# A change to a kernel

A Trainium2 kernel in raw Bass. Each change is traced through the code before it is run; then its result is given, and at the end why.

## The inputs

From the reference program:

~~~python
D_MODEL = 1024
BATCH = 1
SEQ = 256
DEPTH = 2
N_META = 16
N_A_LAYERS = DEPTH // 2
N_B_LAYERS = DEPTH - N_A_LAYERS
CONV_W = 3
N_HEADS = 8
QK_NOPE_DIM = 128
QK_ROPE_DIM = 64
V_DIM = 128
Q_RANK = 384
KV_RANK = 256
ROPE_THETA = 10000.0
Q_BLOCK = 128
N_GROUPS = 8
EXPERTS_PER_GROUP = 8
N_EXPERTS = N_GROUPS * EXPERTS_PER_GROUP
TOP_K_IN_GROUP = 2
D_EXPERT = 256
EXPERT_BLOCK = 128
NORM_EPS = 1e-6
MIX_WIDTH = 2 * D_MODEL
HEAD_DIM = 128
HGRN_WIDTH = MIX_WIDTH // 2
NSA_WIDTH = MIX_WIDTH - HGRN_WIDTH
HGRN_HEADS = HGRN_WIDTH // HEAD_DIM
NSA_HEADS = NSA_WIDTH // HEAD_DIM
NSA_KV_GROUPS = 2
NSA_HEADS_PER_GROUP = NSA_HEADS // NSA_KV_GROUPS
KV_WIDTH = NSA_KV_GROUPS * HEAD_DIM
N_BRANCHES = 3
HGRN_CHUNK = 64
CMP_BLOCK = 32
CMP_STRIDE = 16
SEL_BLOCK = 64
N_SELECT = 16
WINDOW = 512
ROPE_THETA_2 = 500000.0
ROT_DIM = HEAD_DIM // 4
FORCE_SCORE = 1e4
IN_COLS = sum(IN_SPLITS)
_drawn_inputs = setup_inputs
def setup_inputs(seed=0):
    out = dict(first_inputs(seed))
    for name, value in second_inputs(seed + 1).items():
        if name != "x":
            out[name + "_2"] = value
    return out
def setup_inputs(seed=0):
    import zlib
    import numpy as np
    out = dict(_drawn_inputs(seed))
    spreads = {}
    factors = {'kv_norm_g': 6.676,
     'ckv_norm_g': 6.503,
     'cq_norm_g': 8.0,
     'cmp_pos_k_2': 8.0,
     'cmp_b1_k_2': 64.0,
     'cmp_b1_v_2': 8.0}
    for name, (base, spread) in spreads.items():
        noise = np.random.default_rng([zlib.crc32(name.encode()), seed]).standard_normal(out[name].shape)
        drawn = base * np.exp(spread * noise) if base else spread * noise
        out[name] = __import__('jax').numpy.asarray(drawn.astype(out[name].dtype))
    for name, factor in factors.items():
        out[name] = (out[name] * factor).astype(out[name].dtype)
    return out
~~~

## The kernel

This version passes the check below. Parts that the changes do not touch are left out, as marked.

~~~python
from contextlib import ExitStack
import concourse.bass as bass
from concourse import mybir
F32 = mybir.dt.float32
BF16 = mybir.dt.bfloat16
F32R = mybir.dt.float32r
I32 = mybir.dt.int32
U32 = mybir.dt.uint32
ALU = mybir.AluOpType
ACT = mybir.ActivationFunctionType
AX = mybir.AxisListType.X
P = 128
D = 1024
DC = D // P
META = 16
SEQ = 256
T = META + SEQ
TT = 3
TP = TT * P
HEADS = 8
EPS = 1e-6
UNIT = 2048
RING = 6
PAIRS_OF_SLOTS = RING // 2
G = 8
EG = 8
NE = G * EG
QUADS = NE // 4
SLOT = 32
# ... lines 30 to 35 left out
NCMP = 15
# ... lines 37 to 40 left out
CONV_UNITS = 16
MLA_UNITS = 12
L2_UNITS = 42
FIRST_2 = CONV_UNITS + MLA_UNITS
ARENA = 28272
F_F, F_Q, F_NQ, F_KS, F_KW, F_KC, F_VC, F_HZ, F_NZ = 0, 8, 16, 24, 26, 28, 30, 32, 40
SPLITS = dict(hq=1024, hf=1024, hi=1024, hz=1024, nq=1024, kc=256, vc=256, ks=256, vs=256, kw=256, vw=256, ng=24, nz=1024)
def units_2():
    at, first = 0, {}
# ... lines 50 to 61 left out
U_HF, U_HI, U_KC, U_VC, U_KS, U_KW, U_NQ, U_VS, U_VW, U_NZ, U_HZ = 0, 8, 12, 13, 14, 15, 16, 20, 21, 22, 26
FIRST = [("unit", u) for u in range(U_HI)]
JOBS = [[("unit", U_HI), ("unit", U_HI + 1)],
        [("unit", U_KC), ("unit", U_HI + 2)],
        [("unit", U_VC), ("unit", U_HI + 3)],
        [("unit", U_KS), ("unit", U_NQ), ("c1", 0)],
# ... lines 68 to 74 stand in the diff
BEFORE_HEADS = [("unit", U_NZ), ("unit", U_HZ)]
IN_HEADS = [("unit", u) for u in (U_NZ + 1, U_HZ + 1, U_NZ + 2, U_HZ + 2, U_HZ + 3, U_NZ + 3)]
GATED = {1: (0, 1), 3: (2, 3), 4: (4,), 5: (5,)}
HGRN_AT = {1: 0, 2: 1, 4: 2, 5: 3}
MAKES = FIRST + [m for job in JOBS for m in job] + BEFORE_HEADS + IN_HEADS
def tiles_2():
    at, out = 0, {}
    for what, n in MAKES:
# ... lines 83 to 87 left out
    at, out = 0, {}
    for what, n in MAKES:
# ... lines 90 to 92 left out
FETCHED, LAST_FETCHED = fetched_2()
SPLIT_2 = [m[0] == "unit" for m in MAKES if m[0] in ("unit", "c1")] + [True] * 8
PLAN = [(n % PAIRS_OF_SLOTS, split, 16 * (n // PAIRS_OF_SLOTS + 1))
# ... lines 96 to 107 left out
    at, out = 0, {}
# ... lines 109 to 112 left out
CONST_AT, CONST_N = offsets(CONST)
# ... lines 114 to 118 left out
    def next(self, sem, k=1):
        self.seen[sem.name] = self.seen.get(sem.name, 0) + k
        self.eng.wait_ge(sem, self.seen[sem.name])
class Chain(Turns):
# ... lines 123 to 125 left out
    def link(self, ins, sem=None):
        sem = sem or self.sem
        ins.then_inc(sem, 1)
        self.next(sem)
def build(nc, h_in, consts_in, vecs_in, dense, experts, out):
    with ExitStack() as ctx:
# ... lines 132 to 140 left out
        consts = sb("consts", [P, CONST_N])
        vecs, vecs_parts = sb_both("vecs", [P, VEC_N])
        hT = sb("hT", [P, DC, T])
# ... lines 144 to 150 left out
        small = {n: sb(f"{n}_bf16", [P, P], BF16) for n in ("ident", "ones", "upper", "mask")}
# ... lines 152 to 155 left out
        at_flat = sb("at", [P, UNIT])
        b_at = at_flat[:, :].rearrange("p (k t) -> p k t", k=PAIRS)
        psum = ctx.enter_context(nc.psum_tensor("banks", [P, 8, 512], F32))
        flat = psum[:, :, :].rearrange("p b n -> p (b n)")
        def C(name):
            a, n = CONST_AT[name]
            return consts[:, a:a + n]
# ... lines 163 to 197 left out
        b2 = {n: sem(f"b2_{n}") for n in (
            "lb_d lb_e pj_done pj_copied ng_done gate_ready sig_done lin_ready ln_done lv_d lv_e lv_kq lv_mm lv_at "
            "av_done o_copied osq osum olog oroot o_h rope_done kp_ready crope_done cs_ready ce_done c1_exp c1_ready z_ready "
            "sc_done mx_ready e_done p_ready pt_done pta_copied ptb_copied pv_done o_n "
            "wo_done wo_copied x_new n_new oh_hi oh_lo on_hi on_lo at_zero g_hi").split()}
# ... lines 203 to 222 left out
        mo_xs, mo_st, mo_stw, mo_sw = a(DC, P), a(TT, 4, SLOT), a(TT, 4, SLOT), a(TP)
        mo_silu, mo_h, mo_ht, mo_y = a(2 * P), a(2 * P), a(2, P), a(D)
        mo_rank, mo_w, mo_tmp = a(TT, NE), a(TT, NE), a(TT, NE)
        r8 = [a(TT, 8) for _ in range(10)]
        r1 = [a(TT) for _ in range(10)]
# ... lines 228 to 261 left out
        b_at_0 = a.at
# ... lines 263 to 268 stand in the diff
        c1_parts = [x[:, HEADS * SEQ:HEADS * SEQ + P] for x in (hT[:, :, :].rearrange("p c t -> p (c t)"), x2_flat)]
# ... lines 270 to 272 left out
        b_lb, b_lbi, b_lbt, b_bl, n_gate = a(2, 8), a(2, 8), a(2, 8), a(8), a(2, 24)
# ... lines 274 to 276 left out
        b_ns = [p_parts[:, F_F:F_F + DC, :], n_parts]
        b_ohs = [p_parts[:, F_Q:F_Q + HEADS, :], p_parts[:, F_HZ:F_HZ + HEADS, :]]
# ... lines 279 to 283 left out
        n_kc, n_vc, n_crt = a(2, NCMP), a(2, P), a(2, NCMP)
# ... lines 285 to 290 left out
        def wide(v):
            return v.rearrange("p a b -> p (a b)")
        block = ctx.enter_context(nc.Block())
        @block.sync
        def _(sp):
# ... lines 296 to 299 left out
            for n, x in enumerate(tokens_in):
                sp.dma_start(wide(hT[:, :, :])[:, n * half:n * half + half], h_in[:, n * half:n * half + half]).then_inc(x, 16)
            free = [None] * RING
            n_dense = 0
            def load_dense(*uses):
                nonlocal n_dense
                for use in uses:
                    slot = PLAN[n_dense][0]
                    if free[PAIRS_OF_SLOTS + slot]:
                        sp.wait_ge(*free[PAIRS_OF_SLOTS + slot])
                    sp.dma_start(ring[:, slot, :], dense[n_dense]).then_inc(landed[slot], 16)
# ... lines 311 to 313 left out
            def experts_first(layer, units):
                for u in units:
                    slot = u if u < RING else u - RING
                    use = (free if u < RING else free_more)[slot]
                    if use:
                        sp.wait_ge(*use)
# ... lines 320 to 326 stand in the diff
                        sp.wait_ge(route["lg_done"], layer + 1)
# ... lines 328 to 386 left out
        def _(pe):
            t = Turns(pe)
            n_unit, n_tile, n_split = 0, 0, 0
            def mm(o, lhsT, rhs, k, n):
                return pe.matmul(o, lhsT, rhs, start=(k == 0), stop=(k == n - 1))
            def mm3(o, lhsT, rhs, k, n):
                pe.matmul(o, lhsT[0], rhs[0], start=(k == 0), stop=False)
                pe.matmul(o, lhsT[0], rhs[1], start=False, stop=False)
                return pe.matmul(o, lhsT[1], rhs[0], start=False, stop=(k == n - 1))
            def whole_unit(a, b):
                nonlocal n_unit
                (slot, _, count), n_unit = PLAN[n_unit], n_unit + 1
                pe.wait_ge(landed[slot], count)
# ... lines 400 to 408 left out
            def both(views, *index):
                return [x[(slice(None), *index)] for x in views]
            every = slice(None)
            def norm_sum(sq, n, w, bank):
                for c in range(n):
# ... lines 414 to 422 stand in the diff
                    yield
            def logits(layer, k):
                if k == 0:
                    pe.wait_ge(moe_sem[layer]["sw_ready"], 1)
                    mm(psum[:, 0, 0:TT * 73], C("ident"), mo_sw[:, 0:TT * 73], 0, 2)
                wr = V(f"wr{layer}").rearrange("p (k n) -> p k n", k=8)
                t.next(route["x_gain"])
                for i in range(TT):
                    pe.matmul(psum[:, 0, i * 72:i * 72 + 72], mo_n[:, k, i * P:i * P + P], wr[:, k, :],
                              start=False, stop=False)
                t.next(nrm_sq)
                for i in range(TT):
                    n = min(P, T - i * P)
                    m = pe.matmul(psum[0:n, 0, TT * 72 + i:TT * 72 + i + 1], squares[:, k, i * P:i * P + n], C("ones")[:, 0:1],
                                  start=False, stop=False)
                if k == 7:
                    m = mm(psum[:, 0, 0:TT * 73], C("ident"), mo_sw[:, 0:TT * 73], 1, 2)
                return m
# ... lines 441 to 455 left out
            def residual(layer, src, begin):
# ... lines 457 to 466 left out
                for u in range(1, 4):
                    w = unit(8, 256, begun=True)
                    for half in range(2):
# ... lines 470 to 472 left out
                        for k in range(8):
                            rest(half, k)
# ... lines 475 to 486 stand in the diff
                        w = unit(8, 256, begun=True)
                        if j == part == 0:
# ... lines 489 to 506 left out
            def moe(layer):
# ... lines 508 to 515 left out
                for i in range(TT + 1):
                    n = min(i, TT - 1) + 1
# ... lines 518 to 530 stand in the diff
                    pe.wait_ge(s["sw_ready"], i + 1)
                    for c in range(DC):
# ... lines 533 to 537 left out
                half = pe.value_load(n_iter[0:1, 2 + layer:3 + layer], min_val=QUADS // 2, max_val=QUADS * ROUNDS // 2)
                def quad(i, odd):
# ... lines 540 to 547 stand in the diff
                                          start=(k == 0), stop=(k == 7), tile_position=(0, 32 * e))
# ... lines 549 to 569 left out
                    quad(pair * 2 + 1, True)
# ... lines 571 to 576 stand in the diff
                    next(ready)
                    for c in range(2):
                        m = mm3(psum[:, c, 0:T], both(w, k, slice(c * P, c * P + P)), both(ml_kvs, k, every), k, 8)
# ... lines 580 to 595 left out
                mm(psum[:, 6, 0:T], C("rotm"), ml_kr, 0, 1).then_inc(ml["krot_done"], 1)
                n_out = 0
                def tile(n=4):
                    nonlocal n_out
                    if n_out >= n:
                        pe.wait_ge(ml["pj_copied"], n_out - n + 1)
                    n_out += 1
                    return 7 if n == 1 else (n_out - 1) % 4
# ... lines 604 to 666 left out
                for h in range(HEADS):
# ... lines 668 to 681 left out
                    if h == HEADS - 2:
                        pe.wait_ge(ml["pj_copied"], n_out)
# ... lines 684 to 696 left out
            def layer2(layer):
                nonlocal n_tile
# ... lines 699 to 704 stand in the diff
                    if fresh[k]:
                        t.next(x_lo)
                        fresh[k] = False
                def bank(only=None):
                    nonlocal n_tile
                    n_tile += 1
                    if only is None:
                        if n_tile > 4:
                            pe.wait_ge(b2["pj_copied"], n_tile - 4)
                        return (n_tile - 1 - first_tile) % 4
                    free = n_tile - (1 if only == 7 else 2)
                    pe.wait_ge(b2["pj_copied"], free)
                    return only
                def tile(u, half, only=None):
                    nonlocal w
                    if half == 0:
                        w = unit(8, 256, begun=True)
                    o = psum[:, bank(only), 0:SEQ]
                    cut = slice(half * P, half * P + P)
                    for k in range(8):
                        rest(half, k)
                        normed_2(k)
                        if UNITS_2[u][0] == "v":
                            m = mm3(o, both(b_ns, k, cut), both(w, k, every), k, 8)
                        else:
                            m = mm3(o, both(w, k, cut), both(b_ns, k, every), k, 8)
                    m.then_inc(b2["pj_done"], 1)
# ... lines 732 to 742 left out
                def make(what, n):
                    if what == "unit":
                        if n == FIRST[0][1]:
                            both_tiles(n)
                            return
                        tile(n, 0)
                        tile(n, 1)
                        return
                    if what == "rot":
                        pe.wait_ge(b2["pj_copied"], first_tile + MADE["unit", n])
                        src = b_p[0:32, UNITS_2[n][1]:UNITS_2[n][1] + 2, :]
                        m = mm(psum[0:32, bank(), :], C("rotn")[0:32, :], wide(src), 0, 1)
                    if what == "c1":
                        b = bank()
                        kv, part = n // 2, n % 2
                        if part == 0:
                            t.next(b2["kp_ready"])
                        v = whole_unit(16, P)
                        for k in range(16):
                            e = k % 4
                            m = pe.matmul(psum[SLOT * e:SLOT * e + 2 * NCMP, b, 0:P], wide(n_kp[kv][:, 16 * part + k]), v[:, k, :],
                                          start=(k < 4), stop=(k >= 12), tile_position=(0, SLOT * e))
                    if what == "c1sum":
                        o = psum[:, bank(), 0:2 * NCMP]
                        pe.wait_ge(b2["pj_copied"], first_tile + MADE["c1", 2 * n + 1])
                        for part in range(2):
                            m = mm(o, c1_parts[part], C("stack"), part, 2)
                    if what == "c2":
                        o = psum[:, bank(), :]
                        t.next(b2["c1_ready"])
                        if n == 0:
                            m = mm(o[:, 0:2 * NCMP], V(f"w2k{layer}"), wide(n_c1[0]), 0, 1)
                        else:
                            for g in range(2):
                                m = mm(o[0:NCMP, g * P:g * P + P], n_c1[1][:, g, :], V(f"w2v{layer}"), 0, 1)
                    if what == "crot":
                        o = psum[0:32, bank(), 0:2 * NCMP]
                        pe.wait_ge(b2["pj_copied"], first_tile + MADE["c2", 0])
                        m = mm(o, C("rotn")[0:32, :], wide(n_kc[0:32]), 0, 1)
                    m.then_inc(b2["pj_done"], 1)
                for m in FIRST[:4]:
# ... lines 784 to 794 stand in the diff
                    for m in JOBS[job]:
                        make(*m)
                    for part in range(2):
# ... lines 798 to 803 stand in the diff
                        for h in heads:
                            if job == 7:
                                m = mm(flat[:, 2048 + h * P:2048 + h * P + P], b_ke[:, h, 0:P], b_qe[:, h, P:SEQ], 0, 1)
# ... lines 807 to 811 left out
                def scores(h):
                    if h >= 2:
                        pe.wait_ge(b2["e_done"], HEADS * layer + h - 1)
                    for br, keys in ((0, F_KS), (1, F_KW)):
                        k = b_p[:, keys + h // 4, :]
                        for i, at, n in ((0, 0, P), (1, P, SEQ)):
                            b = 2 * (h % 2) + br
                            mm(psum[:, b, at:at + n], b_p[:, F_NQ + h, i * P:i * P + P], k[:, 0:n], 0, 2)
                            m = pe.matmul(psum[:, b, at + n - P:at + n], small["ident"][:, :], small["mask"][:, :], start=False, stop=True)
                    m.then_inc(b2["sc_done"], 1)
# ... lines 822 to 833 stand in the diff
                    v = [b_v[:, h // 2, i, (h % 2) * P:(h % 2) * P + P] for i in range(2)]
# ... lines 835 to 845 left out
                pe.wait_ge(b2["pj_copied"], n_tile)
# ... lines 847 to 905 left out
                        pe.wait_ge(b2["pj_copied"], n_tile)
# ... lines 907 to 938 left out
        def _(act):
# ... lines 940 to 949 left out
            def copy(o, i):
                return act.activation(o, i, ACT.Copy)
            to_split = [n for n, (_, split, _) in enumerate(PLAN) if split]
            def upper(last):
                while to_split and to_split[0] <= last:
                    slot, _, count = PLAN[to_split.pop(0)]
                    act.wait_ge(landed[slot], count)
                    copy(ring_parts[:, PAIRS_OF_SLOTS + slot, :], ring[:, slot, :]).then_inc(w_hi, 1)
# ... lines 958 to 987 left out
            def moe(layer):
# ... lines 989 to 999 left out
                for n in range(2):
                    act.wait_ge(route["dg_ready"], 2 * layer + n + 1)
                    act.activation(wide(r8[2 + 4 * n]), wide(r8[1 + 4 * n]), ACT.Exp).then_inc(route["exp_done"], 1)
                act.wait_ge(route["xr_done"], layer + 1)
                for i in range(TT):
# ... lines 1005 to 1012 stand in the diff
                with act.Fori(0, n) as i:
# ... lines 1014 to 1017 left out
                    copy(mo_sw[:, :], psum[:, 2, 0:TP]).then_inc(s["sw_ready"], 1)
                    act.wait_ge(s["used"], i * QU + 10)
                    copy(mo_y[:, 0:512], psum[:, 4, :]).then_inc(s["ya_ready"], 1)
# ... lines 1021 to 1028 left out
            def mla():
# ... lines 1030 to 1088 left out
                for h in range(HEADS):
                    t.next(ml["pt_done"])
                    pt, b = ml_pt[h % 2], 4 + h % 2
                    copy(pt[:, 0:2 * T - P], psum[:, b, 0:2 * T - P]).then_inc(ml["pt_copied"], 1)
                    n = T - 2 * P
                    copy(pt[0:n, 2 * T - P:2 * T - P + n], psum[0:n, b, 2 * T - P:2 * T - P + n]).then_inc(ml["pt_copied"], 1)
# ... lines 1095 to 1098 left out
                    if h == HEADS - 1:
                        upper(u + 10)
                    t.next(ml["pv_done"])
# ... lines 1102 to 1111 stand in the diff
                    n_tile += 1
                    if what == "unit":
                        kind, to = UNITS_2[n]
                        o = b_v[:, to, half, :] if kind == "v" else (b_ke if n < U_HF + 4 else b_p)[:, to + half, :]
                        m = copy(o, psum[:, b, 0:SEQ])
                    if what == "rot":
                        if n != U_KS:
                            t.next(b2["rope_done"])
                        m = copy(wide(n_rt[0:32]), psum[0:32, b, :])
                    if what == "c1":
                        for e in range(4):
                            rows = slice(SLOT * e, SLOT * e + 2 * NCMP)
                            m = copy(c1_parts[n % 2][rows, :], psum[rows, b, 0:P])
                    if what == "c1sum":
                        act.activation(wide(n_c1[n]), psum[:, b, 0:2 * NCMP], ACT.Identity, bias=V(f"b1{'kv'[n]}{layer}"))\
                           .then_inc(b2["pj_copied"], 1)
                        act.wait_ge(b2["pj_copied"], n_tile)
                        if n:
                            act.wait_ge(b2["c1_ready"], 2 * layer + 1)
                        act.activation(wide(n_ce), wide(n_c1[n]), ACT.Exp, scale=-1.0).then_inc(b2["c1_exp"], 1)
                        continue
                    if what == "c2":
                        if n == 0:
                            m = copy(wide(n_kc), psum[:, b, 0:2 * NCMP])
                        else:
                            m = copy(wide(n_vc[0:NCMP]), psum[0:NCMP, b, 0:2 * P])
                    if what == "crot":
                        m = copy(wide(n_crt[0:32]), psum[0:32, b, 0:2 * NCMP])
                    m.then_inc(b2["pj_copied"], 1)
            def layer2(layer):
# ... lines 1142 to 1146 left out
                for c in range(DC):
                    t.next(b2["n_new"])
                    copy(b_ns[0][:, c, :], b_n[:, c, :]).then_inc(x_hi, 1)
                if layer == 0:
                    t.next(nrm_sum)
                    act.activation(root_x, psum[:, 5, 0:SEQ], ACT.Sqrt, scale=1.0 / D, bias=eps[:, :]).then_inc(nrm_root, 1)
                    t.next(b2["lb_d"])
                    act.activation(wide(b_lbt), wide(b_lbt), ACT.Exp).then_inc(b2["lb_e"], 1)
                for m in FIRST[:4]:
                    land(*m, layer)
                f = wide(b_ke)
                act.wait_ge(b2["pj_copied"], LAYER_TILES * layer + 8)
# ... lines 1159 to 1167 stand in the diff
                    land(*m, layer)
                half_d = [b_d[:, part * D:part * D + D] for part in range(2)]
                for job in range(9):
                    if job < 8:
                        for x in half_d:
                            t.next(b2["lv_d"])
                            act.activation(x, x, ACT.Exp).then_inc(b2["lv_e"], 1)
# ... lines 1175 to 1177 left out
                def gate(units):
                    for _, u in units:
                        act.wait_ge(b2["pj_copied"], LAYER_TILES * layer + MADE["unit", u])
# ... lines 1181 to 1193 left out
                act.activation(wide(n_cs), wide(n_cs), ACT.Exp).then_inc(b2["ce_done"], 1)
# ... lines 1195 to 1197 left out
                copy(wide(b_ke), flat[:, 2048:4096]).then_inc(b2["o_copied"], 1)
# ... lines 1199 to 1201 left out
                act.activation(wide(b_qe), flat[:, 2048:4096], ACT.Ln, scale=1.0 / P, bias=eps[:, :]).then_inc(b2["olog"], 1)
                t.next(b2["olog"])
                act.activation(wide(b_qe), wide(b_qe), ACT.Exp, scale=-0.5).then_inc(b2["oroot"], 1)
                exps(1)
# ... lines 1206 to 1215 stand in the diff
                        land(*IN_HEADS[h], layer, halves=(1,), only=7)
                    if h == 0:
                        gate(BEFORE_HEADS)
                    if h >= len(IN_HEADS):
# ... lines 1220 to 1241 stand in the diff
            moe(1)
            t.next(nrm_sum)
            act.activation(root[:, 0:SEQ], psum[:, 2, 0:SEQ], ACT.Sqrt, scale=1.0 / D, bias=eps_2[:, :]).then_inc(nrm_root, 1)
# ... lines 1245 to 1247 left out
        def _(gp):
# ... lines 1249 to 1251 left out
            def split_unit(n):
                slot = PLAN[n][0]
                gp.wait_ge(w_hi, n + 1)
                for at in (slice(0, UNIT // 2), slice(UNIT // 2, UNIT)):
# ... lines 1256 to 1262 stand in the diff
                gp.tensor_copy(hi, gates).then_inc(b2["g_hi"], 1)
                t.next(b2["g_hi"])
                lower(V(f"wng{layer}", vecs_parts), gates, hi).then_inc(b2["g_hi"], 1)
                t.next(b2["g_hi"])
                if layer:
                    gp.wait_ge(b2["av_done"], layer)
                gp.memset(wide(b_at), 0.0).then_inc(b2["at_zero"], 1)
                for h in range(HEADS):
# ... lines 1271 to 1276 left out
                    lower(b_ons[1][:, h, :], b_p[:, F_NZ + h, :], b_ons[0][:, h, :]).then_inc(b2["on_lo"], 1)
# ... lines 1278 to 1294 left out
        def _(v):
# ... lines 1296 to 1298 left out
            def lower_units(last):
                nonlocal n_split
                while n_split < len(to_split) and to_split[n_split] <= last:
                    if to_split[n_split] in BY_POOL:
                        n_split += 1
                        v.wait_ge(w_ready, 2 * n_split)
                        continue
                    slot, n_split = PLAN[to_split[n_split]][0], n_split + 1
                    v.wait_ge(w_hi, n_split)
                    for at in (slice(0, UNIT // 2), slice(UNIT // 2, UNIT)):
                        v.tensor_tensor(ring_parts[:, slot, at], ring[:, slot, at], ring_parts[:, PAIRS_OF_SLOTS + slot, at],
                                        ALU.subtract).then_inc(w_ready, 1)
# ... lines 1311 to 1323 left out
            def tt(o, a, b, op, sem=None):
                t.link(v.tensor_tensor(o, a, b, op), sem)
            def ts(o, a, s1, op1, s2=None, op2=None, sem=None):
                t.link(v.tensor_scalar(o, a, s1, s2, op1, op2) if op2 else v.tensor_scalar(o, a, s1, None, op1), sem)
            def stt(o, a, s, b, op1, op2, sem=None):
                t.link(v.scalar_tensor_tensor(o, a, s, b, op1, op2), sem)
            def red(o, a, op, sem=None):
                t.link(v.tensor_reduce(o, a, AX, op), sem)
            def rep(a, n):
                return a.unsqueeze(len(a.shape)).to_broadcast([*a.shape, n])
            def rep_mid(a, n):
                return a.unsqueeze(1).to_broadcast([a.shape[0], n, a.shape[1]])
            def residual(layer):
                s = moe_sem[layer]
                gain = V(f"ffn{layer}")
                for c in range(DC):
# ... lines 1340 to 1346 left out
                    if c == 2:
                        v.memset(mo_y[:, 0:512], 0.0).then_inc(s["ya_ready"], 1)
# ... lines 1349 to 1356 stand in the diff
                t.link(v.memset(cv_z[:, 0:2], 0.0))
# ... lines 1358 to 1364 left out
                for j in range(4):
                    lower_units(3 * j + 3)
                    for half in range(2):
# ... lines 1368 to 1371 left out
                        ts(cv_t, cv_z[:, 0:T], cw[:, 0, c:c + 1], ALU.mult)
# ... lines 1373 to 1379 stand in the diff
                if layer == 0:
# ... lines 1381 to 1391 left out
                gmax, gsum, pg = r1[0], r1[1], r1[2]
# ... lines 1393 to 1396 left out
                part = flat_tmp.rearrange("p (t g e) -> p t g e", t=TT, g=G)
# ... lines 1398 to 1401 left out
                prob, one, two = r8[6], r8[7], r8[8]
# ... lines 1403 to 1410 left out
                def over_groups(o, src, sem=None):
                    tt(o.rearrange("p t (g e) -> p t g e", g=G), rep(grp, 8),
                       src.unsqueeze(2).to_broadcast([P, TT, G, 8]), ALU.mult, sem)
# ... lines 1414 to 1425 stand in the diff
                def slots(quad4, base):
                    which = rep(mo_rank[:, :, bass.ds(quad4, 4)], SLOT)
# ... lines 1428 to 1430 left out
                def add(i, c):
                    v.wait_ge(s["cmb_done"], i * DC + c + 1)
                    v.tensor_tensor(hT[:, c, :], hT[:, c, :], psum[:, 6 + c % 2, 0:T], ALU.add).then_inc(s["add_done"], 1)
# ... lines 1434 to 1439 left out
                t.link(v.tensor_copy(n_iter[:, 2 + layer:3 + layer], r_c))
# ... lines 1441 to 1446 stand in the diff
                    ts(g_both[:, :], g_both[:, :], EPS, ALU.add)
                    t.link(v.tensor_copy(g_squares, rep(g_both[:, :], P)), both_gains)
# ... lines 1449 to 1451 left out
                with v.Fori(0, n) as i:
                    v.wait_ge(s["st_ready"], i + 1)
# ... lines 1454 to 1460 stand in the diff
                    v.tensor_tensor(mo_h, mo_silu, psum[:, 3, 256:512], ALU.mult).then_inc(s["h_ready"], 1)
                    v.wait_ge(s["ht_done"], i + 1)
                    v.tensor_copy(wide(mo_ht), psum[:, 3, 0:256]).then_inc(s["ht_ready"], 1)
# ... lines 1464 to 1473 left out
            def rope(x, rot, cos, sin, tmp, sem=None):
                tt(tmp, rot, sin, ALU.mult)
                tt(x, x, cos, ALU.mult)
                tt(x, x, tmp, ALU.add, sem)
            def mla():
# ... lines 1479 to 1519 left out
                for h in range(HEADS):
                    if h + 1 < HEADS:
                        probs(h + 1)
                    if h + 2 < HEADS:
# ... lines 1524 to 1530 stand in the diff
                tt(b_bl, lg[:, 0], lg[:, 1], ALU.max)
                tt(b_lbt, lg, rep_mid(b_bl, 2), ALU.subtract, b2["lb_d"])
# ... lines 1533 to 1541 left out
            def both_norms():
# ... lines 1543 to 1545 left out
                for c in range(DC + 1):
                    if c < DC:
                        v.scalar_tensor_tensor(b_n[:, c, :], h[:, c, :], g_both[:, c:c + 1], root[:, 0:SEQ], ALU.mult, ALU.mult)\
                         .then_inc(b2["n_new"], 1)
                    if c:
# ... lines 1551 to 1556 stand in the diff
                    m = v.scalar_tensor_tensor(x2[:, c, :], h[:, c, :], V("fing")[:, c:c + 1], root_x, ALU.mult, ALU.mult)
                m.then_inc(b2["x_new"], DC)
# ... lines 1559 to 1561 left out
            def layer2(layer):
                made = LAYER_TILES * layer
                def landed_by(what, n):
                    v.wait_ge(b2["pj_copied"], made + MADE[what, n])
                at = FIRST_2 + L2_UNITS * layer
                if layer:
# ... lines 1568 to 1574 stand in the diff
                tt(b_g, b_g, rep(b_lbi[:, layer], SEQ), ALU.mult)
                lower_units(at + 6)
# ... lines 1577 to 1729 left out
                for h in range(HEADS):
# ... lines 1731 to 1738 left out
                    v.tensor_copy(pt[0:NCMP, 1, 3 * P:4 * P], psum[0:NCMP, 5, 3 * P:4 * P]).then_inc(b2["ptb_copied"], 1)
# ... lines 1740 to 1744 left out
                    if h + 2 < HEADS:
# ... lines 1746 to 1752 stand in the diff
                t.link(v.reciprocal(root[:, 0:SEQ], root[:, 0:SEQ]))
                gain = V(f"post{layer}")
                for c in range(DC + 1):
# ... lines 1756 to 1758 left out
                    if c:
# ... lines 1760 to 1765 stand in the diff
            mla()
# ... lines 1767 to 1790 left out
    def rotation(half, heads=1):
# ... lines 1792 to 1797 left out
    def tables(theta, dim, at, heads=1):
# ... lines 1799 to 1809 left out
def laid_out(x):
# ... lines 1811 to 1846 left out
        for what, n in MAKES:
# ... lines 1848 to 1856 left out
    both = np.stack([gate, up], axis=5).transpose(0, 1, 3, 4, 2, 5, 6).reshape(2, QUADS, 8, P, UNIT)
# ... lines 1858 to 1872 left out
~~~

## The check

Each version is built for the chip and then run in the instruction-level simulator with its race detector on. The run must end, and the outputs must be finite and agree with the reference within bounds. A version can fail by a data race, a semaphore race, a deadlock, NaN or inf, wrong values, a read of memory that it has not written, or a refusal by the build. The simulator fills memory that was never written with NaN and refuses most reads of bytes that still belong to an earlier tile.

## Change 1, to the kernel above

~~~diff
--- before.py
+++ after.py
@@ -68,7 +68,7 @@
         [("unit", U_NQ + 1), ("c1", 1), ("rot", U_KS), ("rot", U_NQ)],
         [("unit", U_NQ + 2), ("c1sum", 0), ("c1", 2), ("rot", U_NQ + 1)],
         [("unit", U_NQ + 3), ("unit", U_KW), ("c1", 3), ("rot", U_NQ + 2)],
-        [("c1sum", 1), ("rot", U_NQ + 3), ("unit", U_VS), ("rot", U_KW)],
+        [("unit", U_VS), ("c1sum", 1), ("rot", U_NQ + 3), ("rot", U_KW)],
         [("c2", 0), ("c2", 1), ("unit", U_VW), ("crot", 0)]]
 POSITIONS = {2: 0, 3: 1}
 SPLIT_AT = {0: (1, 1), 1: (1, 1), 2: (1, 1), 3: (1, 1), 4: (0, 1), 5: (0, 1), 6: (1, 1), 7: (0, 1)}
@@ -263,6 +263,7 @@
         b_n, b_p, b_v = a(DC, SEQ), a(48, SEQ), a(6, 2, SEQ)
         over = a.at
         b_g, b_k, b_b, b_ke, b_qe = (a(HEADS, SEQ) for _ in range(5))
+        gate_rows = b_qe[0:24, 0, :]
         n_rt = a(2, SEQ)
         n_c1, n_ce = [a(2, NCMP), a(2, NCMP)], a(2, NCMP)
         b_d = hT[:, :, :].rearrange("p c t -> p (c t)")[:, 0:HEADS * SEQ]
@@ -320,7 +321,7 @@
                     sp.dma_start(expert_slot(u), experts[layer, 0, u]).then_inc(moe_sem[layer][f"landed{u}"], 16)
             def load_experts(layer):
                 m = moe_sem[layer]
-                experts_first(layer, range(RING))
+                experts_first(layer, [u for slot in (1, 2, 0) for u in (slot, PAIRS_OF_SLOTS + slot)])
                 sp.wait_ge(pr_done, 8 * layer + 8)
                 for u in range(TWICE, QU):
                     if u == 10:
@@ -414,9 +415,9 @@
                     t.next(nrm_sq)
                     m = mm(psum[:, bank, 0:w], C("ones"), sq[:, c, :], c, n)
                 m.then_inc(nrm_sum, 1)
-            def keep_clock(bank, n):
+            def keep_clock(bank, n, wide_=512):
                 for _ in range(n):
-                    mm(psum[:, bank, :], C("ones"), consts[:, 0:512], 0, 1)
+                    mm(psum[:, bank, 0:wide_], C("ones"), consts[:, 0:wide_], 0, 1)
             def split(n):
                 for _ in range(n):
                     t.next(x_lo)
@@ -475,12 +476,13 @@
                             m = mm3(psum[:, RESIDUAL[layer][c % 4], 0:T], both(w, k, slice(half * P, half * P + P)),
                                     both(src, k, every), k, 8)
                         m.then_inc(pr_done, 1)
-                        logits(layer, c - 2)
-                logits(layer, DC - 2)
+                        for k in (0, 1) if c == 2 else (c - 1,):
+                            logits(layer, k)
                 logits(layer, DC - 1).then_inc(route["lg_done"], 1)
             def conv():
                 t.next(const_in, 32)
                 norm_sum(squares, DC, T, 7)
+                keep_clock(6, 12, 256)
                 ready = split(DC)
                 for j in range(4):
                     for part in range(3):
@@ -518,13 +520,15 @@
                     for j in range(n):
                         m = mm(psum[:, 7, i * NE:i * NE + NE], small["upper" if j == i else "ones"][:, :], chosen[:, j, :], j, n)
                 m.then_inc(route["rank_done"], 1)
+                keep_clock(0, 1)
                 pe.wait_ge(route["xr_ready"], layer + 1)
                 def prep(n):
                     pe.wait_ge(s["st_ready"], n)
                     for c in range(DC):
                         for i in range(TT):
                             m = mm(flat[:, c * P:c * P + P], mo_row[:, i, c * P:c * P + P], wide(mo_st[:, i]), i, TT)
-                    m.then_inc(s["prep_done"], 1)
+                        if c % 4 == 3:
+                            m.then_inc(s["prep_done"], 1)
                 def combine(i):
                     pe.wait_ge(s["ya_ready"], i + 1)
                     pe.wait_ge(s["yd_ready"], i + 1)
@@ -540,8 +544,9 @@
                     def weights(u):
                         pe.wait_ge(s[f"landed{u}"], i * 16 + 16)
                         return expert_slot(u, odd).rearrange("p (e n) -> p e n", e=4)
-                    pe.wait_ge(s["xs_ready"], i + 1)
                     for k in range(8):
+                        if k % 4 == 0:
+                            pe.wait_ge(s["xs_ready"], i * 2 + (k // 4 + 1))
                         w = weights(k)
                         for e in range(4):
                             m = pe.matmul(psum[32 * e:32 * e + 32, 3, :], mo_xs[:, k, 32 * e:32 * e + 32], w[:, e, :],
@@ -571,6 +576,7 @@
                 combine(half * 2)
             def mla():
                 norm_sum(squares, DC, T, 5)
+                keep_clock(6, 4)
                 ready = split(DC)
                 w = unit(8, 256)
                 for k in range(8):
@@ -699,6 +705,7 @@
                 first_tile = n_tile
                 if layer:
                     norm_sum(b_qe, DC, SEQ, 7)
+                    keep_clock(6, 4)
                 fresh = [True] * DC
                 w = None
                 def normed_2(k):
@@ -784,11 +791,16 @@
                     make(*m)
                 wng = [x.rearrange("p (k n) -> p k n", k=8) for x in (wng_hi[:, :], V(f"wng{layer}", vecs_parts))]
                 pe.wait_ge(b2["g_hi"], 2 * layer + 2)
+                for k in range(8):
+                    m = mm3(psum[0:24, 4, 0:SEQ], both(wng, k, every), both(b_ns, k, every), k, 8)
+                m.then_inc(b2["ng_done"], 1)
+                for m in FIRST[4:6]:
+                    make(*m)
+                t.next(b2["gate_ready"])
                 for i in range(2):
-                    for k in range(8):
-                        m = mm3(psum[:, 4, i * 24:i * 24 + 24], both(b_ns, k, slice(i * P, i * P + P)), both(wng, k, every), k, 8)
+                    m = pe.transpose(psum[:, 5, i * 24:i * 24 + 24], gate_rows[:, i * P:i * P + P], C("ident")[0:24, 0:24])
                 m.then_inc(b2["ng_done"], 1)
-                for m in FIRST[4:]:
+                for m in FIRST[6:]:
                     make(*m)
                 t.next(b2["gate_ready"])
                 for job in range(9):
@@ -798,6 +810,9 @@
                         heads = range(4 * part, 4 * part + 4)
                         if job:
                             pe.wait_ge(b2["lv_at"], 18 * layer + 2 * job - (part == 0 and job < 8))
+                        if job == 7 and part == 0:
+                            pe.wait_ge(b2["pj_copied"], n_tile - 3)
+                            keep_clock((n_tile - first_tile) % 4, 1)
                         if job < 8:
                             t.next(b2["lv_kq"])
                         keys, queries = (b_ke, b_qe) if job < 8 else (b_k, b_p[:, F_Q:F_Q + HEADS])
@@ -822,12 +837,14 @@
                 t.next(b2["rope_done"], 6)
                 t.next(b2["crope_done"])
                 pe.wait_ge(b2["pj_copied"], n_tile)
-                for i in range(2):
+                def compressed_scores(i):
                     for h in range(HEADS):
-                        m = mm(psum[:, i, 3 * P + h * NCMP:3 * P + (h + 1) * NCMP], b_p[:, F_NQ + h, i * P:i * P + P],
-                               n_kc[:, h // 4, :], 0, 1)
+                        mm(psum[:, i, 3 * P + h * NCMP:3 * P + (h + 1) * NCMP], b_p[:, F_NQ + h, i * P:i * P + P],
+                           n_kc[:, h // 4, :], 0, 1)
+                compressed_scores(0)
+                tile(BEFORE_HEADS[0][1], 0, 2)
+                compressed_scores(1)
                 scores(0)
-                tile(BEFORE_HEADS[0][1], 0, 2)
                 tile(BEFORE_HEADS[0][1], 1, 3)
                 t.next(b2["lv_at"], 18)
                 for h in range(HEADS):
@@ -1005,8 +1022,9 @@
                     m = act.activation(mo_row[:, i, :], flat[:, 512 + i * D:512 + i * D + D], ACT.Copy, scale=r_t[:, i:i + 1])
                 m.then_inc(route["xr_ready"], 1)
                 def tokens(n):
-                    act.wait_ge(s["prep_done"], n)
-                    copy(wide(mo_xs), flat[:, 0:D]).then_inc(s["xs_ready"], 1)
+                    for half in range(2):
+                        act.wait_ge(s["prep_done"], n * 2 + (half - 1))
+                        copy(wide(mo_xs[:, 4 * half:4 * half + 4, :]), flat[:, half * 512:half * 512 + 512]).then_inc(s["xs_ready"], 1)
                 tokens(1)
                 act.wait_ge(route["iter_ready"], layer + 1)
                 n = act.value_load(n_iter[0:1, layer:layer + 1], min_val=QUADS, max_val=QUADS * ROUNDS)
@@ -1102,10 +1120,12 @@
                     copy(ml_os[0][:, h, :], psum[:, 6, 0:T])
                     copy(ml_o[:, h, :], psum[:, 6, 0:T]).then_inc(ml["o_ready"], 1)
             n_tile = 0
-            def land(what, n, layer, halves=(0, 1), only=None):
+            def upper_ahead(what, n, layer):
+                upper(FIRST_2 + L2_UNITS * layer + FETCHED[what, n] + 2)
+            def land(what, n, layer, halves=(0, 1), only=None, ahead=True):
                 nonlocal n_tile
-                if what in ("unit", "c1") and 0 in halves:
-                    upper(FIRST_2 + L2_UNITS * layer + FETCHED[what, n] + 2)
+                if what in ("unit", "c1") and 0 in halves and ahead:
+                    upper_ahead(what, n, layer)
                 for half in halves if what == "unit" else (0,):
                     b = (n_tile - LAYER_TILES * layer) % 4 if only is None else only
                     t.next(b2["pj_done"])
@@ -1159,9 +1179,11 @@
                 act.activation(wide(b_g), f, ACT.Sigmoid)
                 act.activation(wide(b_k), f, ACT.Sigmoid, scale=-1.0).then_inc(b2["sig_done"], 1)
                 t.next(b2["ng_done"])
-                act.activation(wide(n_gate), psum[:, 4, 0:48], ACT.Sigmoid).then_inc(b2["gate_ready"], 1)
+                act.activation(gate_rows, psum[0:24, 4, 0:SEQ], ACT.Sigmoid).then_inc(b2["gate_ready"], 1)
                 for m in FIRST[4:6]:
                     land(*m, layer)
+                t.next(b2["ng_done"])
+                copy(wide(n_gate), psum[:, 5, 0:48]).then_inc(b2["gate_ready"], 1)
                 t.next(b2["lin_ready"])
                 act.activation(wide(b_g), wide(b_g), ACT.Ln).then_inc(b2["ln_done"], 1)
                 for m in FIRST[6:]:
@@ -1206,10 +1228,16 @@
                 for h in range(HEADS):
                     pt = n_pt[h % 2]
                     if h < len(IN_HEADS):
-                        land(*IN_HEADS[h], layer, halves=(0,), only=7)
+                        land(*IN_HEADS[h], layer, halves=(0,), only=7, ahead=False)
                     t.next(b2["pt_done"])
                     copy(pt[:, 0, 0:3 * P], psum[:, 4, 0:3 * P]).then_inc(b2["pta_copied"], 1)
                     copy(pt[0:NCMP, 0, 3 * P:4 * P], psum[0:NCMP, 4, 3 * P:4 * P]).then_inc(b2["pta_copied"], 1)
+                    if h in HGRN_AT:
+                        t.next(b2["o_h"])
+                        at = HGRN_AT[h]
+                        copy(b_ohs[0][:, 2 * at:2 * at + 2, :], b_p[:, F_HZ + 2 * at:F_HZ + 2 * at + 2, :]).then_inc(b2["oh_hi"], 1)
+                    if h < len(IN_HEADS):
+                        upper_ahead(*IN_HEADS[h], layer)
                     if h + 2 < HEADS:
                         exps(h + 2)
                     if h < len(IN_HEADS):
@@ -1220,22 +1248,20 @@
                         upper(FIRST_2 + L2_UNITS * layer + LAST_FETCHED + h - len(IN_HEADS) + 2)
                     if h in GATED:
                         gate([IN_HEADS[n] for n in GATED[h]])
-                    if h in HGRN_AT:
-                        t.next(b2["o_h"])
-                        at = HGRN_AT[h]
-                        copy(b_ohs[0][:, 2 * at:2 * at + 2, :], b_p[:, F_HZ + 2 * at:F_HZ + 2 * at + 2, :]).then_inc(b2["oh_hi"], 1)
                     t.next(b2["o_n"])
                     copy(b_ons[0][:, h, :], b_p[:, F_NZ + h, :]).then_inc(b2["on_hi"], 1)
                 upper(FIRST_2 + L2_UNITS * layer + LAST_FETCHED + 4)
                 upper(FIRST_2 + L2_UNITS * layer + LAST_FETCHED + 5)
                 for c in range(DC):
-                    upper(FIRST_2 + L2_UNITS * layer + LAST_FETCHED + 6 + c // 2)
+                    upper(FIRST_2 + L2_UNITS * layer + LAST_FETCHED + 6 + min(c // 2, 2))
                     if c == DC - 2:
                         root_table()
                     act.wait_ge(b2["wo_done"], 16 * layer + DC + c + 1)
                     square(b_qe[:, c, :], psum[:, c, 0:SEQ])
                     copy(b_p[:, c, :], psum[:, c, 0:SEQ]).then_inc(b2["wo_copied"], 1)
                 norm_root(D, SEQ, 0, loaded=True)
+                if layer == 0:
+                    upper(FIRST_2 + L2_UNITS * layer + LAST_FETCHED + 9)
             conv()
             moe(0)
             mla()
@@ -1256,7 +1282,7 @@
                     lower(ring_parts[:, slot, at], ring[:, slot, at], ring_parts[:, PAIRS_OF_SLOTS + slot, at]).then_inc(w_ready, 1)
             def layer2(layer):
                 if layer:
-                    gp.wait_ge(b2["ng_done"], layer)
+                    gp.wait_ge(b2["ng_done"], 2 * layer)
                 else:
                     t.next(b2["n_new"], DC)
                 gates, hi = V(f"wng{layer}"), wng_hi[:, :]
@@ -1349,8 +1375,8 @@
                         v.memset(mo_y[:, 512:1024], 0.0).then_inc(s["yd_ready"], 1)
                     tt(hT[:, c, :], hT[:, c, :], psum[:, RESIDUAL[layer][c % 4], 0:T], ALU.add, pr_add)
                     v.tensor_scalar(mo_n[:, c, 0:T], hT[:, c, :], gain[:, c:c + 1], None, ALU.mult).then_inc(route["x_gain"], 1)
-                    if c == 3:
-                        lower_units((CONV_UNITS, FIRST_2)[layer] - 1)
+                    if c in (1, 3):
+                        lower_units((CONV_UNITS, FIRST_2)[layer] - 2 + c // 2)
             def conv():
                 v.memset(eps_2[:, :], EPS * EPS)
                 t.link(v.memset(eps[:, :], EPS), eps_set)
@@ -1373,7 +1399,7 @@
                         for k in range(1, 3):
                             stt(cv_t, cv_z[:, k:T + k], cw[:, k, c:c + 1], cv_t, ALU.mult, ALU.add)
                         tt(cv_yt[:, c, :], cv_t, psum[:, (6 * j + half) % 8, 0:T], ALU.mult, cv_y)
-                    lower_units(min(3 * j + 5, CONV_UNITS - 2))
+                    lower_units(min(3 * j + 5, CONV_UNITS - 3))
                 residual(0)
             def moe(layer):
                 s = moe_sem[layer]
@@ -1414,12 +1440,6 @@
                 over_groups(chosen[:, :, :], r8[0], route["route_ready"])
                 red(gsum, r8[2], ALU.add)
                 ts(r1[7], r1[6], 1.0, ALU.add)
-                tt(r1[7], r1[7], gsum, ALU.mult)
-                t.link(v.reciprocal(pg, r1[7]))
-                tt(two, two, rep(r1[6], 8), ALU.mult)
-                tt(one, one, two, ALU.add)
-                tt(one, one, rep(pg, 8), ALU.mult)
-                over_groups(mo_w, one)
                 v.wait_ge(route["rank_done"], layer + 1)
                 rank = psum[:, 7, 0:TT * NE].rearrange("p (t n) -> p t n", t=TT)
                 stt(mo_rank, rank, 1.0, chosen[:, :, :], ALU.add, ALU.mult, s["add_done"])
@@ -1441,6 +1461,12 @@
                 ts(r_c, r_c, -2.0, ALU.add)
                 t.link(v.tensor_copy(n_last[:, layer:layer + 1], r_c))
                 t.link(v.tensor_copy(n_iter[:, layer:layer + 1], r_n), route["iter_ready"])
+                tt(r1[7], r1[7], gsum, ALU.mult)
+                t.link(v.reciprocal(pg, r1[7]))
+                tt(two, two, rep(r1[6], 8), ALU.mult)
+                tt(one, one, two, ALU.add)
+                tt(one, one, rep(pg, 8), ALU.mult)
+                over_groups(mo_w, one)
                 if layer:
                     v.wait_ge(route["xr_done"], layer + 1)
                     tt(g_both[:, :], V("fing"), V("fing"), ALU.mult)
@@ -1454,7 +1480,7 @@
                     v.wait_ge(s["stw_done"], i + 1)
                     v.tensor_tensor(mo_stw, mo_st, rep(mo_w[:, :, bass.ds((i % QUADS) * 4, 4)], SLOT), ALU.mult)\
                      .then_inc(s["stw_ready"], 1)
-                    v.wait_ge(s["prep_done"], i + 1)
+                    v.wait_ge(s["prep_done"], i * 2 + 2)
                     v.wait_ge(s["stw_ready"], i + 1)
                     slots(((i + 1) % QUADS) * 4, ((i + 1) // QUADS) * SLOT)
                     v.wait_ge(s["silu_done"], i + 1)
@@ -1524,7 +1550,7 @@
                         maxima(h + 2)
                     if h in (2, 4):
                         lower_units(CONV_UNITS + 7 + h // 2)
-                lower_units(FIRST_2 - 2)
+                lower_units(FIRST_2 - 3)
                 residual(1)
             def bounds():
                 lg = V("lbl").rearrange("p (l c) -> p l c", l=2)
@@ -1551,6 +1577,8 @@
                         t.next(x_hi)
                         v.tensor_tensor(b_ns[1][:, c - 1, :], b_n[:, c - 1, :], b_ns[0][:, c - 1, :], ALU.subtract).then_inc(x_lo, 1)
                 t.next(b2["n_new"], DC)
+            def carried():
+                h = hT[:, :, META:T]
                 t.next(nrm_root)
                 t.link(v.reciprocal(root_x, root_x))
                 for c in range(DC):
@@ -1568,7 +1596,9 @@
                     norm(x2, DC, SEQ, [(b_n, V(f"pre{layer}"), b2["n_new"], b_ns)])
                 else:
                     both_norms()
-                if layer == 0:
+                    lower_units(at + 2)
+                    carried()
+                    lower_units(at + 3)
                     bounds()
                 lower_units(at + 5)
                 t.next(b2["sig_done"])
@@ -1746,7 +1776,7 @@
                         maxima(h + 2)
                     lower_next(1)
                     output(h)
-                lower_units(at + LAST_FETCHED + 7 + (2 if layer == 0 else 0))
+                lower_units(at + LAST_FETCHED + 7 + (1 if layer == 0 else 0))
                 t.next(b2["wo_copied"], DC)
                 y = b_p[:, 0:DC, :]
                 t.next(nrm_root)
@@ -1760,6 +1790,8 @@
                         t.next(dve_chain)
                         v.tensor_tensor(x2[:, c - 1, :], x2[:, c - 1, :], y[:, c - 1, :], ALU.add).then_inc(b2["x_new"], 1)
                 t.next(b2["x_new"], DC)
+                if layer == 0:
+                    lower_units(at + LAST_FETCHED + 9)
             flat_tmp = wide(mo_tmp)
             conv()
             moe(0)
~~~

### Trace

1. Hunks in order.
- JOBS[6]: U_VS moves first.
- `gate_rows` is a view of b_qe.
- Expert slots load in order 1,4,2,5,0,3.
- `keep_clock` takes a width; it is added in conv (bank 6), moe (bank 0), mla (bank 6), layer2 (bank 6) and job 7 (next ring bank).
- logits run one k earlier.
- prep_done and xs_ready count two per trip.
- The gate product becomes [24,256] in bank 4, sigmoid into `gate_rows`, then transposes into bank 5; ng_done and gate_ready count two per layer.
- Compressed scores surround a tile into bank 2.
- ACT head order and its `upper` calls move.
- The Pool waits ng_done `2 * layer`.
- DVE: `lower_units` targets move, mo_w is computed later, `both_norms` is split into itself and `carried`, and `bounds` comes after `lower_units(at + 3)`.

2. Does the split prep count agree? Trip n=1: PE increments at c=3 (1) and c=7 (2). ACT waits `n * 2 + (half - 1)`, so 1 and 2, and copies flat 0:512 (bank 0), then 512:1024 (bank 1). PE writes bank 1 for c=4..7 while ACT may read bank 0, which are different banks. For quad i=0, PE waits xs_ready 1 at k=0 and 2 at k=4; for i=5, 11 and 12. DVE waits `i * 2 + 2`, which is 12 at i=5, the end of prep 6. The counts agree.

3. Do logits cover every k? c=2 runs k=0 and 1; c=3..7 run 2..6; the trailing call runs 7. At c=2, PE needs x_gain 2, produced by DVE's c=1, whose pr_done 2 is already issued. DVE then lowers unit 14 after c=1 and 15 at c=3; PE needs them at c=4 and c=6. Unit 15 shares slot 0 with unit 12, consumed by c=0 and 1. Every k occurs once.

4. Can `gate_rows` collide with b_qe? ACT writes it after ng_done, behind PE's layer-1 `norm_sum(b_qe...)` in PE's in-order matmuls. The transposes take [24,128] fp32 with a 24x24 identity and fill 48 columns of bank 5. ACT's earlier read of bank 5 for root_x precedes the gate_ready increment that PE awaits. ACT copies bank 5 before Ln and ln_done. PE's second `t.next(b2["gate_ready"])` precedes the jobs that use banks 4 to 7. The printed producers and readers are ordered; DVE's reads of n_gate are left out.

5. Is job 7's keep_clock bank free? The next tile is number n_tile+1, so the bank's last user is n_tile-3. `pe.wait_ge(b2["pj_copied"], n_tile - 3)` names exactly that copy.

6. Does moving the mo_w arithmetic lose a value? `two`, `one`, `gsum` and r1[6] must survive to after iter_ready. Lines 1428 to 1439 are partly left out, so reuse there cannot be read. The printed reader of mo_w is DVE's later loop, after the new position.

7. Layer 0 of the second part, DVE order after the change:
`both_norms()`, `lower_units(at + 2)`, `carried()`, `lower_units(at + 3)`, `bounds()`.
Here at = FIRST_2 = 16 + 12 = 28, so the new call before `bounds` lowers through unit 31. All FIRST entries are "unit", hence True in SPLIT_2, so unit 31 is in to_split. For it DVE executes `v.wait_ge(w_hi, n_split)`, or, if the unit belongs to BY_POOL, waits w_ready, whose producer `split_unit` itself waits w_hi. Both branches need ACT's `upper` of unit 31.

8. When can ACT reach that? The printed ACT sequence is contiguous: eight x_hi copies, then for layer 0 nrm_sum and the root, `t.next(b2["lb_d"])`, the Exp with lb_e, and only then `for m in FIRST[:4]: land(...)`. `land` calls `upper_ahead`, which gives FIRST_2 + FETCHED + 2. No `upper` stands between the x_hi copies and the lb_d wait. lb_d is incremented only inside `bounds`, by `tt(b_lbt, lg, rep_mid(b_bl, 2), ALU.subtract, b2["lb_d"])`. DVE has not reached `bounds`.

9. Could unit 31 have been uppered earlier, in the left-out lines 1142 to 1146 or before layer2? PLAN puts unit n in slot n % 3, so 28 and 31 share slot 1. `load_dense` waits on that slot's release before landing 31, and the slot holds unit 28's parts until PE has used them. PE uses unit 28 in `both_tiles(FIRST[0])`, which needs the b_ns halves; the high halves come from ACT's x_hi copies. The left-out lines precede those copies, so an `upper(31)` there would wait for data depending on ACT's own later copies. Could FETCHED be counted from 1? That only changes which `land` uppers unit 31; all `land` calls follow the lb_d wait.

10. Old order for comparison: `bounds()` ran right after `both_norms()`, then `lower_units(at + 5)`. lb_d came first, ACT passed into `land`, and its `upper` calls fed DVE. The new order closes the cycle: DVE waits w_hi for unit 31; ACT, which alone increments w_hi, waits lb_d; DVE issues lb_d after its wait. PE may finish unit 28 and the DMA may land 31, yet nobody raises w_hi. DVE issues in order, and ACT is strict FIFO by the Trainium skill's page on TensorE, so neither can pass its wait.

11. Does `lower_units(at + 2)` matter as well? Unit 30 lands in slot 0 without any layer-2 consumption, and ACT may upper it in the left-out lines; that part is not decidable but not needed. `carried` needs nrm_root, which ACT gives before the lb_d wait, so DVE does reach the fatal call if unit 30 is split.

12. Other places, briefly. The tile ahead of `scores(0)` and the earlier o_h wait in ACT's heads depend on DVE lines left out. JOBS[6] keeps the order of units and c1, so the dense fetch sequence is unchanged. The expert load order matches last use: slots 1, 2, then 0. The tail targets LAST_FETCHED+8 and +9 are matched by ACT's uppers in layer 0.

13. Weighing: the possible hazards in steps 6 and 12 lie in unseen lines. The cycle of steps 7 to 10 stands in printed lines and occurs on every schedule, in layer 0 before any later output. The forecast is a hang, with DVE on w_hi and ACT on lb_d.

Verdict before the run: it deadlocks (chance of passing: 9 in 100).

### Result

The version deadlocked.

~~~text
DeadlockException: Deadlock detected!
simulate(): machine quiescent with 41 timeline(s) still parked — deadlock:
  core 0 I-10803: parked on SemWait { wait: SyncWait { sync_type: semaphore, id: 248, ant_name: Some("b2_on_hi"), wait_mode: sem_ge_imm, wait_value: Some(1), wait_reg: None }, receive_overhead_ns: 35 }
  core 0 I-11871: parked on SemWait { wait: SyncWait { sync_type: semaphore, id: 109, ant_name: Some("w_hi"), wait_mode: sem_ge_imm, wait_value: Some(31), wait_reg: None }, receive_overhead_ns: 7 }
[cut]
~~~

## Trying a fix

Steps 7 to 10 found this ring, but step 11 left its earlier link open. w_hi 31 is likely unit 30, counted as in `gp.wait_ge(w_hi, n + 1)`, so `lower_units(at + 2)` already stalls ahead of `bounds`. The b2_on_hi wait for 1 is Pool's, starved by ACT at lb_d.

~~~diff
--- before.py
+++ after.py
@@ -1597,7 +1597,6 @@
                 else:
                     both_norms()
-                    lower_units(at + 2)
+                    lower_units(at + 1)
                     carried()
-                    lower_units(at + 3)
                     bounds()
                 lower_units(at + 5)
~~~

The wait for 31 implies that units 28 and 29 had passed, so `lower_units(at + 1)` cannot stall. `carried` needs only nrm_root, `bounds` then gives lb_d, and `lower_units(at + 5)` covers units 30 to 33 while ACT lands FIRST, as in the passing order. No buffer gains a new overlap here. The remaining risk is a second fault in the gate transposes or in ACT's moved o_h wait, whose DVE partners are left out. Chance of passing: 83 in 100.

The patched version passed the check.

The pass confirms that this order ends the hang in the simulator; the patched version was not run on a chip. The patch cures the fault. It takes both early calls out of the way, so the pass does not tell them apart: that the one before `carried` blocked first rests on the wait value and on Pool's numbering. The part of the message that is shown does not print ACT's wait at `lb_d`; that half of the ring is read from the code. It gives up lowering unit 30 ahead of `carried` and unit 31 ahead of `bounds`, a part of the change. Calling `bounds()` before both calls would also break the cycle, untested. "The b2_on_hi wait for 1 is Pool's" is a likely reading: the message names no engine.

## Why change 1 failed

The rule comes from the code: `w_hi` is raised only by ACT's `upper`, and `lb_d` only by DVE's `bounds`. DVE must therefore issue `lb_d` before it waits for any unit whose `upper` stands behind ACT's own wait. Before the change, `bounds()` came before `lower_units(at + 5)`, the first printed call that reached those units.

A chip would hang too: the Trainium skill's TensorE page calls ACT and DVE strict FIFO, so neither wait would end.

The trace in hindsight. The forecast was right, by the right cycle. Step 8 decided it: ACT is held at `lb_d`, with no `upper` between its x_hi copies and that wait.

Step 10, "DVE waits w_hi for unit 31", is false: by Pool's numbering unit 31 needs a count of 32, while the run stopped one unit earlier.

Step 11, "DVE does reach the fatal call if unit 30 is split", rested on a condition that was not met: DVE parks in the call before `carried`. Its open doubt, that ACT may upper unit 30 in left-out lines, is settled: it did not.

Steps 1 and 12, "JOBS[6]", are false: counting the printed entries from 0, the changed one is JOBS[7].

Steps 6 and 12 rested partly on left-out lines; the patched version, which keeps those hunks, passed, and so settles their doubts for the simulator.

To carry over. When in-order waits on one engine are placed ahead of an increment that another engine awaits, check whether that other engine can satisfy them before its own wait. Convert the wait value to a unit number to find the first call that blocks.
